# A change to a kernel

A Trainium2 kernel in raw Bass. Each change is traced through the code before it is run; then its result is given, and at the end why.

## The inputs

From the reference program:

~~~python
D_MODEL = 1024
BATCH = 1
SEQ = 512
DEPTH = 1
ATT_HEADS = 8
ATT_KV_HEADS = 2
ATT_HEAD_DIM = 64
ROT_DIM = ATT_HEAD_DIM // 4
ROPE_THETA = 500000.0
WINDOW = 128
ATT_BLOCK = 128
HG_HEADS = 4
HG_DIM = 128
HG_CHUNK = 64
ATT_WIDTH = ATT_HEADS * ATT_HEAD_DIM
KV_WIDTH = ATT_KV_HEADS * ATT_HEAD_DIM
HG_WIDTH = HG_HEADS * HG_DIM
MIX_WIDTH = ATT_WIDTH + HG_WIDTH
IN_SIZES = (ATT_WIDTH, KV_WIDTH, KV_WIDTH, HG_WIDTH, HG_WIDTH, HG_WIDTH, HG_WIDTH, HG_WIDTH)
IN_WIDTH = ATT_WIDTH + 2 * KV_WIDTH + 5 * HG_WIDTH
D_FF = 2816
FFN_RES_WEIGHT = 0.5
EPS = 1e-6
NEG_INF = -1e30
kernel_name = "hymba_swa_hgrn2_macaron_encoder"
_drawn_inputs = setup_inputs
def setup_inputs(seed: int = 0) -> dict:
    key = jax.random.key(seed)
    ks = jax.random.split(key, 24)
    f32 = jnp.float32
    def w(k, shape, fan_in):
        return jax.random.normal(k, shape, f32) * (fan_in ** -0.5)
    def gain(k, shape):
        return 1.0 + 0.02 * jax.random.normal(k, shape, f32)
    return {
        "x": jax.random.normal(ks[0], (BATCH, SEQ, D_MODEL), f32),
        "ffn1_pre_norm": gain(ks[1], (DEPTH, D_MODEL)),
        "ffn1_post_norm": gain(ks[2], (DEPTH, D_MODEL)),
        "ffn1_w_gate": w(ks[3], (DEPTH, D_MODEL, D_FF), D_MODEL),
        "ffn1_w_up": w(ks[4], (DEPTH, D_MODEL, D_FF), D_MODEL),
        "ffn1_w_down": w(ks[5], (DEPTH, D_FF, D_MODEL), D_FF),
        "mix_pre_norm": gain(ks[6], (DEPTH, D_MODEL)),
        "mix_post_norm": gain(ks[7], (DEPTH, D_MODEL)),
        "w_in": w(ks[8], (DEPTH, D_MODEL, IN_WIDTH), D_MODEL),
        "attn_sink": 0.5 * jax.random.normal(ks[9], (DEPTH, ATT_HEADS), f32),
        "attn_out_norm": gain(ks[10], (DEPTH, ATT_WIDTH)),
        "hgrn_lb_fwd": 0.1 * jax.random.normal(ks[11], (DEPTH + 1, HG_WIDTH), f32),
        "hgrn_lb_bwd": 0.1 * jax.random.normal(ks[12], (DEPTH + 1, HG_WIDTH), f32),
        "hgrn_out_norm": gain(ks[13], (DEPTH, HG_DIM)),
        "w_out": w(ks[14], (DEPTH, MIX_WIDTH, D_MODEL), MIX_WIDTH),
        "ffn2_pre_norm": gain(ks[15], (DEPTH, D_MODEL)),
        "ffn2_post_norm": gain(ks[16], (DEPTH, D_MODEL)),
        "ffn2_w_gate": w(ks[17], (DEPTH, D_MODEL, D_FF), D_MODEL),
        "ffn2_w_up": w(ks[18], (DEPTH, D_MODEL, D_FF), D_MODEL),
        "ffn2_w_down": w(ks[19], (DEPTH, D_FF, D_MODEL), D_FF),
    }
def setup_inputs(seed=0):
    import zlib
    import numpy as np
    out = dict(_drawn_inputs(seed))
    spreads = {}
    factors = {'ffn1_pre_norm': 3.014,
     'ffn1_post_norm': 4.543,
     'mix_post_norm': 11.357,
     'attn_sink': 8.0,
     'attn_out_norm': 55.595,
     'hgrn_lb_fwd': 153.344,
     'hgrn_lb_bwd': 32.487,
     'hgrn_out_norm': 95.633,
     'ffn2_pre_norm': 19.771,
     'ffn2_post_norm': 121.066}
    for name, (base, spread) in spreads.items():
        noise = np.random.default_rng([zlib.crc32(name.encode()), seed]).standard_normal(out[name].shape)
        drawn = base * np.exp(spread * noise) if base else spread * noise
        out[name] = __import__('jax').numpy.asarray(drawn.astype(out[name].dtype))
    for name, factor in factors.items():
        out[name] = (out[name] * factor).astype(out[name].dtype)
    return out
~~~

## The kernel

This version passes the check below. Parts that the changes do not touch are left out, as marked.

~~~python
import numpy as np
import concourse.bass as bass
from concourse import mybir
from contextlib import ExitStack
P = 128
TOK = 512
D = 1024
F = 2816
KD = D // P
KF = F // P
KP = KF // 2
TT = TOK // P
HQ, HKV, DH = 8, 2, 64
G = HQ // HKV
NH = 4
ROT = 16
THETA = 500000.0
WINDOW = 128
EPS = 1e-6
SCALE = DH ** -0.5
NSLOT = 4
TAIL = 4
BIG = 8e30
# ... lines 24 to 29 left out
SRING = 3
# ... lines 31 to 35 left out
MIX_UNITS = 26
OUT = MIX + MIX_UNITS
# ... lines 38 to 44 left out
def mixer_beats():
    counts = (3,) * 10 + (2,) + (1, 1, 1, 1, 1, 2, 1, 1, 1, 1, 1) + (0, 2, 1, 2, 1, 1, 1, 1, 1, 1, 1) + (1, 2, 1, 2, 1, 2, 1, 2, 0, 0, 0)
    parts = [(n, p) for n in range(4 + 3, MIX_UNITS) for p in range(4)]
    return parts[:8], [[parts.pop(8) for _ in range(c)] for c in counts]
# ... lines 49 to 56 left out
    out += [("y", 3, h, c) for h in range(2) for c in range(TT)]
    return out
def host_tables():
    pos = np.arange(TOK, dtype=np.float32)
    half = ROT // 2
    inv = np.exp(np.float32(-np.log(THETA)) * np.arange(half, dtype=np.float32) * np.float32(2.0 / ROT)).astype(np.float32)
# ... lines 63 to 76 stand in the diff
    band = np.where(np.abs(k - q) <= WINDOW, 0.0, -BIG).astype(np.float32)
    levels = []
    s = np.arange(P)
    for lv in range(7):
        h = 1 << lv
        m = np.zeros((P, 2, TT, P // (2 * h), h), np.float32)
        for side in range(2):
            for b in range(P // (2 * h)):
                hit = (s // (2 * h) == b) & ((s // h) % 2 != side)
# ... lines 86 to 92 stand in the diff
def encoder_layer(nc, io, out):
    fp32, f32r, u8 = mybir.dt.float32, mybir.dt.float32r, mybir.dt.uint8
    ALU, ACT, AX = mybir.AluOpType, mybir.ActivationFunctionType, mybir.AxisListType
    ctx = ExitStack()
    with ctx:
        def sb(name, shape, dt=fp32, to=ctx):
            return to.enter_context(nc.sbuf_tensor(name, shape, dt))
        def sem(name):
            return ctx.enter_context(nc.semaphore(name))
# ... lines 102 to 108 left out
        ident = sb("ident", [P, P])
# ... lines 110 to 115 left out
        WH, WL = sb("WH", [P, NSLOT, SLOT], f32r), sb("WL", [P, NSLOT, SLOT], f32r)
        TMP = sb("TMP", [P, 2, TOK])
        SQ = sb("SQ", [P, 2, TOK])
        SQX = sb("SQX", [P, 2, TOK])
        AT01 = sb("AT01", [P, 2, TOK])
        XH = sb("XH", [P, KD, TOK], f32r)
        with nc.sbuf_tensor("YB", [P, KD, TOK], fp32) as YB:
            pass
        XL = sb("XL", [P, KD, TOK], f32r)
        ps = [ctx.enter_context(nc.psum_tensor(f"ps{b}", [P, 512], fp32)) for b in range(8)]
        BC = ps[7]
        def place(*wanted):
# ... lines 128 to 139 stand in the diff
            ("at_OS", [P, 8 * K], fp32), ("GP2", [P, 2, TOK], fp32), ("GQ2", [P, 2, TOK], fp32), ("at_kT", [P, 10 * K], fp32),
            ("ELb", [P, 2, SLOT], f32r))
        _, S = place(("to_S", [P, 83 * K + K // 2], fp32), ("S", [P, SRING, 3 * P], fp32))
        EH, EL = ([x[:, b, :] for x in pair for b in range(2)] for pair in ((EHa, EHb), (ELa, ELb)))
        KZ = (kT, kT1)
        PT = TMP
        AT = [AT01[:, 0, :], AT01[:, 1, :], GT[:, 0, :], GT[:, 1, :]]
        GTREE = (GT, SQ)
        HG = [Qh[:, 0, :]] + [W[:, 0, h, :] for h in range(1, NH)]
        GP, GQ = {1: TMP, 2: GP2, 3: TMP}, {1: SQ, 2: GQ2}
# ... lines 150 to 152 left out
        m8, nm8, l8, e8, r8 = ([small[:, 48 + 16 * n + 8 * b:56 + 16 * n + 8 * b] for b in range(2)] for n in range(5))
        oss, oroot, orr = (small[:, 128 + 16 * n:144 + 16 * n] for n in range(3))
        ass, aroot, arr = (small[:, 176 + 4 * n:180 + 4 * n] for n in range(3))
        raw_full = [sem(f"raw_full{s}") for s in range(NSLOT)]
        hi_done, lo_done = sem("hi_done"), sem("lo_done")
# ... lines 158 to 164 stand in the diff
        y_ready, squared, z_done, y_summed, root_y = (sem(n) for n in ("y_ready", "squared", "z_done", "y_summed", "root_y"))
        x_ready, root_x, xhat_ready, x_turned, xh_ready, xl_ready = (
            sem(n) for n in ("x_ready", "root_x", "xhat_ready", "x_turned", "xh_ready", "xl_ready"))
        gate_sig, gate_taken, up_scaled, h_ready = (sem(n) for n in ("gate_sig", "gate_taken", "up_scaled", "h_ready"))
        vchain, pchain = sem("vchain"), sem("pchain")
        wide_ready, wide_sig, wide_taken = (sem(n) for n in ("wide_ready", "wide_sig", "wide_taken"))
        proj_taken, proj_sig, decay_done = sem("proj_taken"), sem("proj_sig"), sem("decay_done")
        query_tanh = sem("query_tanh")
        keys_grown, keys_mixed = sem("keys_grown"), sem("keys_mixed")
# ... lines 174 to 180 stand in the diff
        s_ready, s_max, s_exp, s_soft, nm_ready, e_ready = (
            sem(n) for n in ("s_ready", "s_max", "s_exp", "s_soft", "nm_ready", "e_ready"))
        pt_ready, pt_even, pt_odd, att_pv_done, att_copied = (
            sem(n) for n in ("pt_ready", "pt_even", "pt_odd", "att_pv_done", "att_copied"))
        aroot_ready, att_mixed = sem("aroot_ready"), sem("att_mixed")
        turned_a, turned_o, o_gated, mixh_a, mixh_o, mixl_a, mixl_o = (
            sem(n) for n in ("turned_a", "turned_o", "o_gated", "mixh_a", "mixh_o", "mixl_a", "mixl_o"))
        stored = sem("stored")
        w_of = {s: (io[f"ffn{s}_w_gate"][0].rearrange("(k p) f -> p k f", p=P),
                    io[f"ffn{s}_w_up"][0].rearrange("(k p) f -> p k f", p=P),
                    io[f"ffn{s}_w_down"][0].rearrange("(k p) f -> p k f", p=P)) for s in (1, 2)}
        w_in = io["w_in"][0].rearrange("(k p) f -> p k f", p=P)
# ... lines 193 to 199 stand in the diff
        GATES = [n for n, u in enumerate(MIXU) if u[0] == "gate"]
        COPIED = [n for n, u in enumerate(MIXU) if u[0] in ("k", "v", "q")]
        SQUARES = squares()
        def bank_of(n):
            i = NARROW.index(n)
            return i % 4 if i < 12 else i % 2
        def before_in_bank(n):
            return [m for m in NARROW if m < n and bank_of(m) == bank_of(n)][-1:]
        def item_at(beat):
            return beat - ATT_BEAT
        def att_item(i):
# ... lines 211 to 216 stand in the diff
        def copied_count(i):
            return i // 2 + 1
        def chunk(c):
            return slice(c * P, (c + 1) * P)
        def half_k(h):
            return slice(4 * h, 4 * h + 4)
        def y_bank(s, c, h):
            return ps[(4, 2, 6, 4)[c] + h] if s == 2 else ps[(0 if h else 4) + c]
        def z_count(s, c, h):
            return 8 * (s - 1) + (2 * c + h if s == 2 else 4 * h + c) + 1
        def square_count(*what):
            return SQUARES.index(what) + 1
        def half_count(s, c, h):
            return 8 * s + 2 * c + h + 1
        def turn_bank(s, c, h):
            return y_bank(s, c, h) if s else ps[(2 if c == 1 else 4) + h]
# ... lines 233 to 246 left out
        def whole_decay(h, lv):
            if lv == 0:
                return Fg[:, h % 2, :, :]
            return GTREE[h % 2][:, :, GOFF[lv]:GOFF[lv] + (TOK >> lv)]
# ... lines 251 to 254 left out
        def _(sp):
            def load(n, quarter, src):
                if n >= NSLOT:
                    sp.wait_ge(lo_done, quarter * NSLOT + (n - NSLOT + 1))
                nk = src.shape[1]
                dst = raw[:, n % NSLOT, 0:nk * src.shape[2]].rearrange("p (k f) -> p k f", k=nk)
                sp.dma_start(dst, src).then_inc(raw_full[n % NSLOT], 16)
            def load_pair(n, j):
                sp.wait_ge(lo_done, n - NSLOT + 1)
                dst = raw[:, n % NSLOT, :].rearrange("p (k s d) -> p s k d", k=KD, s=HKV)
                for s, full in enumerate((raw_full[n % NSLOT], second_full[j])):
                    c = C_Q + (s * G + j) * DH
                    sp.dma_start(dst[:, s], w_in[:, :, c:c + DH]).then_inc(full, 16)
            def load_x(c):
                sp.dma_start(X[:, c, :], io["x"][0, chunk(c), :]).then_inc(x_in[c], 16)
            def norm_weights(to, name):
                sp.dma_start(to[:, :, :], io[name][0].partition_broadcast(P).rearrange("p (h f) -> p h f", h=2)).then_inc(weights_in, 16)
            def load_ffn(s, first):
# ... lines 273 to 277 left out
                with sp.Fori(0, KF // 2 - 1) as i:
                    for b in range(NSLOT):
                        load(first + NSLOT + b, i, (gate, up)[b % 2][:, :, bass.ds(i * (2 * P) + (2 + b // 2) * P, P)])
                for h in range(2):
                    for u in range(KP):
                        load(first + N_UP + KP * h + u, 0, down[:, 2 * u:2 * u + 2, h * TOK:(h + 1) * TOK])
                        if (h, u) == (0, KP - 1):
                            sp.wait_ge(h_ready, KF * s)
                            norm_weights(TMP, f"ffn{s}_post_norm")
                            if s == 1:
                                norm_weights(SQ, "mix_pre_norm")
            sp.dma_start(ident[:, :], io["t_square"][:, 0:P]).then_inc(ident_in, 16)
            load_x(0)
            load_x(1)
            load_ffn(1, FFN1)
            for u, unit in enumerate(MIXU):
                if u == NSLOT:
# ... lines 295 to 302 stand in the diff
                elif unit[0] == "hi":
                    load(MIX + u, 0, w_in[:, unit[1]:unit[1] + 2, C_HI:C_HI + 4 * P])
                elif unit[0] == "gate":
                    load(MIX + u, 0, w_in[:, :, C_HG + unit[1] * P:C_HG + (unit[1] + 1) * P])
                else:
                    c = (C_HQ, C_HFF, C_HFB)[unit[2]] + unit[1] * P if unit[0] == "head" else {"k": C_K, "v": C_V}[unit[0]]
# ... lines 309 to 311 left out
            sp.wait_ge(pv_done, NH)
            sp.wait_ge(s_ready, ITEMS)
# ... lines 314 to 316 left out
            for c in range(TT):
                for h in range(2):
                    sp.wait_ge(x_ready, 16 + 2 * c + h + 1)
                    f = slice(h * TOK, (h + 1) * TOK)
                    sp.dma_start(out[0, chunk(c), f], X[:, c, f]).then_inc(stored, 16)
            sp.wait_ge(stored, 8 * 16)
        @block.gpsimd
        def _(pool):
# ... lines 325 to 337 left out
            def lo_by_parts(n):
                pool.wait_ge(hi_done, n + 1)
                s = n % NSLOT
                for p in range(4):
                    f = slice(p * (SLOT // 4), (p + 1) * (SLOT // 4))
                    ins = pool.tensor_tensor(WL[:, s, f], raw[:, s, f], WH[:, s, f].bitcast(fp32), ALU.subtract)
                ins.then_inc(lo_done, 1)
            def query_gate(h, d):
# ... lines 346 to 350 left out
                pool.tensor_tensor(W[:, b, (Q_F, Q_B)[d], :], Qh[:, b, :], Fg[:, b, d, :], ALU.mult).then_inc(gated, 1)
            def key_sum(h):
# ... lines 353 to 356 left out
                pool.tensor_tensor(KS[:, b, :], W[:, b, K_B, :], W[:, b, K_F, :], ALU.add).then_inc(base_ready, 1)
            def decay_tree(h):
# ... lines 359 to 361 left out
                for lv in range(7):
# ... lines 363 to 365 left out
                    pool.tensor_tensor(whole_decay(h, lv + 1), g[:, :, :, 0], g[:, :, :, 1], ALU.mult).then_inc(tree_grown, 1)
            lo_ffn(FFN1)
            for u in range(MIX_UNITS + 4):
                lo_by_parts(MIX + u)
                made = MIXU[u - 3] if 3 <= u < MIX_UNITS + 3 else ("none",)
# ... lines 371 to 380 left out
        def _(act):
            def hi(n, quarter=0):
                act.wait_ge(raw_full[n % NSLOT], turns(n, quarter) * 16)
                if MIX <= n < OUT and MIXU[n - MIX][0] == "q":
                    act.wait_ge(second_full[MIXU[n - MIX][1]], 16)
                s, to = n % NSLOT, WH[:, n % NSLOT, :]
                if OUT + 4 <= n < FFN2:
                    act.wait_ge(pv_done, NH)
                    to = EH[n - OUT - 4]
# ... lines 390 to 393 left out
                nc.scalar.activation(to, raw[:, s, :], ACT.Copy).then_inc(hi_done, 1)
# ... lines 395 to 403 left out
            def square(to, source, scale, total, *what):
# ... lines 405 to 407 left out
                nc.scalar.activation(to, source, ACT.Square, scale=scale, accum_out=total).then_inc(squared, 1)
# ... lines 409 to 431 left out
            def ffn(f, first):
                preload(ACT.Sigmoid)
                def sig(used, a):
                    act.wait_ge(unit_used, used)
                    nc.scalar.activation(SQX[:, a, :], ps[2 * a][:, :], ACT.Sigmoid).then_inc(gate_sig, 1)
# ... lines 437 to 452 left out
            act.dma_start(TMP[0:1, :, :], io["ffn1_pre_norm"].rearrange("o (h f) -> o h f", h=2)).then_inc(row_in, 16)
            for name in ("hgrn_lb_fwd", "hgrn_lb_bwd"):
                act.dma_start(vec_rows[row:row + 2 * NH, :], io[name].rearrange("r (h p) -> (r h) p", p=P)).then_inc(const_in, 16)
                row += 2 * NH
            act.dma_start(sink[:, :], io["attn_sink"][0].partition_broadcast(P)).then_inc(const_in, 16)
            act.dma_start(vec_rows[4 * NH:NV, :], io["hgrn_out_norm"]).then_inc(const_in, 16)
# ... lines 459 to 501 left out
            def wide_sigmoid(c):
# ... lines 503 to 510 left out
                nc.scalar.activation(SQX[:, c % 2, :], ps[c][:, :], ACT.Sigmoid).then_inc(wide_sig, 1)
            def mix_keys(h, lv):
# ... lines 513 to 520 left out
                half = 1 << lv
                w = W[:, h % 2, K_F, :]
                ap = [w.ap[0], [2 * half, TOK // (2 * half)], [TOK + half, 2], [1, half]]
                mixed = KM[:, lv % 2, :]
                to = mixed.rearrange("p (b s j) -> p b s j", s=2, j=half) if half > 1 else mixed.rearrange("p (b s) -> p b s", s=2)
                nc.scalar.activation(to, bass.AP(w.tensor, w.offset, ap[:3] if half == 1 else ap), ACT.Copy).then_inc(keys_mixed, 1)
            def head_sigmoid(n):
                h, t = MIXU[n][1:]
                act.wait_ge(unit_used, MIX + n + 1)
                if t == 0:
                    q = Qh[:, h % 2, :]
                    nc.scalar.activation(q, ps[bank_of(n)][:, :], ACT.Tanh, scale=0.5).then_inc(query_tanh, 1)
                    act.wait_ge(query_tanh, h + 1)
                    nc.scalar.activation(q, q, ACT.Identity, bias=half_one[:, :], scale=0.5).then_inc(proj_sig, 1)
                else:
                    f, at = Fg[:, h % 2, t - 1, :], 4 * (t - 1) + h
                    nc.scalar.activation(f, ps[bank_of(n)][:, :], ACT.Tanh, scale=0.5).then_inc(proj_sig, 1)
# ... lines 538 to 542 left out
                    nc.scalar.activation(W[:, h % 2, (K_F, K_B)[t - 1], :], f, ACT.Identity, bias=ones[:, :], scale=-1.0)\
                        .then_inc(decay_done, 1)
            for c in range(TT - 1):
                wide_sigmoid(c)
            ahead(MIX + 6)
            wide_sigmoid(TT - 1)
# ... lines 549 to 554 stand in the diff
                if h:
                    act.wait_ge(out_gate_ready, h)
                else:
                    act.wait_ge(squared, square_count("a", 1))
                nc.scalar.activation(SQX[:, 0, :], ps[bank_of(n)][:, :], ACT.Tanh, scale=0.5).then_inc(out_gate_sig, 1)
            def copy_scores(h, g):
# ... lines 561 to 563 left out
                w = slice(0, 2 * P if g == 10 else TOK)
                nc.scalar.activation(SX[:, g - 8, w], ps[4 + (11 * h + g) % 2][:, w], ACT.Copy).then_inc(scores_copied, 1)
            def take_values(h):
                act.wait_ge(pv_done, h + 1)
                if h < NH - 1:
                    nc.scalar.activation(OS[:, :, chunk(h)], BC[:, :].rearrange("p (c v) -> p c v", c=TT), ACT.Copy).then_inc(o_copied, 1)
# ... lines 570 to 573 left out
                nc.scalar.activation(SQX[:, 1, :], BC[:, :], ACT.Square).then_inc(o_squared, 1)
# ... lines 575 to 594 left out
            def root_att(c):
                act.wait_ge(squared, square_count("a", c))
                nc.scalar.activation(aroot[:, c:c + 1], ass[:, c:c + 1], ACT.Sqrt, bias=eps[:, :], scale=1.0 / (HQ * DH))\
                    .then_inc(aroot_ready, 1)
            def high_att(c):
                act.wait_ge(turned_a, c + 1)
                act.wait_ge(unit_used, OUT)
                nc.scalar.activation(XH[:, 0:4, chunk(c)], turned_bank("a", c)[:, :].rearrange("p (k t) -> p k t", k=4),
# ... lines 603 to 612 left out
                    head_sigmoid(n)
            for k in range(BEATS):
                h, g = divmod(k, 11)
                i = item_at(k)
                if g < 7:
# ... lines 618 to 623 stand in the diff
                if k == ROOT_BEAT:
                    root_o(0, 3)
                    root_att(0)
                    root_att(1)
                if k == HIGH_BEAT:
                    high_att(0)
                for n in MADE[k]:
                    at = n + 1
                    if MIXU[n][0] == "head":
                        head_sigmoid(n)
                    elif MIXU[n][0] == "gate":
# ... lines 635 to 679 left out
        def _(pe):
            def three(dst, s, k, xh, xl, first, last):
# ... lines 682 to 684 left out
                return nc.tensor.matmul(dst, WL[:, s, w], xh, start=False, stop=last)
            def three_rows(dst, xh, xl, wh, wl, first, last):
                nc.tensor.matmul(dst, xh, wh, start=first, stop=False)
                nc.tensor.matmul(dst, xl, wh, start=False, stop=False)
                return nc.tensor.matmul(dst, xh, wl, start=False, stop=last)
# ... lines 690 to 719 left out
            def first_units(f, first):
# ... lines 721 to 723 left out
                for part in range(2):
                    t = slice(part * 2 * P, (part + 1) * 2 * P)
                    for u in range(NSLOT):
# ... lines 727 to 738 left out
                        elif not f and u < 2:
                            turn(s, 2 + u)
                            if u:
                                pe.wait_ge(const_in, CONST_IN)
                                nc.tensor.transpose(ps[6][:, 0:NV], vec_rows[:, :], ident[0:NV, 0:NV]).then_inc(vecs_turned, 1)
# ... lines 744 to 784 left out
            for h in range(2):
                mm = nc.tensor.matmul(ps[6 + h][:, :], SQ[0:1, 0, 0:P], TMP[0:1, h, :], start=True, stop=True)
# ... lines 787 to 792 left out
            def wide(n, k0, cs, last):
                s = n % NSLOT
                for c in cs:
                    for kk in range(2):
                        k, w = k0 + kk, slice(kk * TOK, (kk + 1) * TOK)
                        mm = three_rows(ps[c][:, :], XH[:, k, chunk(c)], XL[:, k, chunk(c)], WH[:, s, w], WL[:, s, w], not k, k == KD - 1)
                    if k == KD - 1 and c < last:
# ... lines 800 to 802 left out
            def level_queries(h, lv, c):
                half = 1 << lv
                a = W[:, h % 2, Q_B, c * P:(c + 1) * P]
                return bass.AP(a.tensor, a.offset, [a.ap[0], [(Q_F - Q_B) * TOK + half, 2], [2 * half, P // (2 * half)], [1, half]])
            def scores(h, g):
# ... lines 808 to 814 left out
                to = ps[4 + n % 2]
# ... lines 816 to 823 left out
                if g == 0:
                    for c in range(TT):
                        mm = nc.tensor.matmul(to[:, chunk(c)], KS[:, b, chunk(c)], Qh[:, b, chunk(c)], start=True, stop=True)
                elif g < 8:
                    sides = to[:, :].rearrange("p (s c t) -> p c s t", s=2, c=TT)
                    for c in range(TT):
                        mm = nc.tensor.matmul(sides[:, c], KM[:, (g - 1) % 2, chunk(c)], level_queries(h, g - 1, c), start=True, stop=True)
                elif g == 8:
                    for c in range(TT):
                        o = c ^ 1
                        fwd = o > c
                        mm = nc.tensor.matmul(to[:, chunk(c)], W[:, b, K_F if fwd else K_B, chunk(c)],
                                              W[:, b, Q_F if fwd else Q_B, chunk(o)], start=True, stop=True)
                elif g == 9:
                    for c in range(TT):
                        mm = nc.tensor.transpose(to[:, chunk(c)], W[:, b, K_F if c < 2 else K_B, chunk(c)], ident[:, :])
                else:
                    pe.wait_ge(scores_copied, 3 * h + 2)
                    for c in range(TT):
                        mm = nc.tensor.matmul(to[:, chunk(c // 2)], SX[:, 1, chunk(c)], V[:, c, chunk(h)],
                                              start=not c % 2, stop=c % 2 == 1)
                mm.then_inc(scores_ready, 1)
            def values(h):
                pe.wait_ge(scores_masked, 8 * h + 8)
                pe.wait_ge(scores_copied, 3 * h + 3)
                pe.wait_ge(va_ready, 1)
# ... lines 850 to 852 left out
                for t in range(TT):
                    ahead = t < 2
                    nc.tensor.matmul(BC[:, chunk(t)], SD[:, h % 2, chunk(t)], V[:, t, chunk(h)], start=True, stop=False)
                    nc.tensor.matmul(BC[:, chunk(t)], SX[:, 0, chunk(t ^ 1)], V[:, t ^ 1, chunk(h)], start=False, stop=False)
                    mm = nc.tensor.matmul(BC[:, chunk(t)], W[:, h % 2, Q_B if ahead else Q_F, chunk(t)], SX[:, 2, chunk(ahead)],
                                          start=False, stop=True)
                mm.then_inc(pv_done, 1)
            def turn_unit(n):
# ... lines 861 to 876 stand in the diff
                    pe.wait_ge(wide_taken, NARROW.index(n) + 1)
                elif earlier[0] in HEADED:
                    pe.wait_ge(proj_sig, HEADED.index(earlier[0]) + 1)
                elif earlier[0] in GATES:
                    pe.wait_ge(out_gate_ready, GATES.index(earlier[0]) + 1)
                else:
                    pe.wait_ge(proj_taken, COPIED.index(earlier[0]) + 1)
# ... lines 884 to 895 left out
            for n in range(4, 7):
                bank_free(n)
                whole(MIX + n, 0, ps[bank_of(n)])
            def att_score(i):
                b, n = divmod(i, HQ)
                k0, nk = keys_at(b)
                j, kv = n // 2, n % 2
                if i:
                    pe.wait_ge(s_max, i)
                else:
                    pe.wait_ge(proj_taken, len(COPIED))
                if i < HQ:
                    pe.wait_ge(rope_done, 2 + j)
                nc.tensor.matmul(ps[2][:, 0:nk * P], qT[:, j, chunk(b)], KZ[kv][:, k0 * P:(k0 + nk) * P],
                                 start=True, stop=True).then_inc(s_ready, 1)
            def att_turn(i):
# ... lines 912 to 915 left out
                for c in range(nk):
                    mm = nc.tensor.transpose(ps[3][:, chunk(c)], S[:, i % SRING, chunk(c)], ident[:, :])
                mm.then_inc(pt_ready, 1)
            def att_values(i):
# ... lines 920 to 922 left out
                j, kv = n // 2, n % 2
                if b and not n:
                    pe.wait_ge(att_copied, b)
                head = kv * G + j
                for c in range(nk):
                    mm = nc.tensor.matmul(ps[6][:, head * DH:(head + 1) * DH], PT[:, i % 2, chunk(c)],
                                          VA[:, k0 + c, kv * DH:(kv + 1) * DH], start=not c, stop=c == nk - 1)
                mm.then_inc(att_pv_done, 1)
            def turn_att(c):
# ... lines 932 to 940 left out
                for t in range(4):
                    mm = nc.tensor.transpose(turned_bank("a", c)[:, chunk(t)], AT[c][:, chunk(t)], ident[:, :])
                mm.then_inc(turned_a, 1)
            def turn_o(h):
# ... lines 945 to 953 left out
                for c in range(TT):
                    mm = nc.tensor.transpose(turned_bank("o", h)[:, chunk(c)], OS[:, c, chunk(h)], ident[:, :])
                mm.then_inc(turned_o, 1)
            def out_tile(c, n):
# ... lines 958 to 974 left out
                for h in range(2):
                    f = slice(h * TOK, (h + 1) * TOK)
                    mm = three_rows(y_bank(2, c, h)[:, :], XH[:, n, chunk(c)], XL[:, n, chunk(c)], wh[:, f], wl[:, f], not n, n == KD - 1)
# ... lines 978 to 981 left out
            def part(n, p):
                if not p:
                    bank_free(n)
                quarter_unit(MIX + n, ps[bank_of(n)], p)
            for n, p in FIRST:
                part(n, p)
            for k in range(BEATS):
                i = item_at(k)
                if k == 10:
                    pe.wait_ge(wide_taken, TT)
                scores(*divmod(k, 11))
# ... lines 993 to 999 stand in the diff
                if k and not k % 11:
                    values(k // 11 - 1)
                if att_item(i - 1):
                    att_turn(i - 1)
                if att_item(i - 2):
# ... lines 1005 to 1041 left out
        def _(dve):
            steps = [0]
            def step(ins):
                ins.then_inc(vchain, 1)
                steps[0] += 1
                dve.wait_ge(vchain, steps[0])
            def scale_y(s, c, h):
# ... lines 1049 to 1054 left out
                nc.vector.tensor_tensor(y, y, GP[s][:, h, :].rearrange(four, k=4),
                                        ALU.mult).then_inc(z_done, 1)
            def sum_y(s, c):
                a = 1.0 if s == 2 else 4.0
                dve.wait_ge(squared, square_count("y", s, 0, c))
                nc.vector.tensor_scalar(stats[:, s, MST, c:c + 1], stats[:, s, MS0, c:c + 1], a, a * EPS, ALU.mult, ALU.add).then_inc(y_summed, 1)
            def add_y(s, c):
                dve.wait_ge(root_y, 4 * (s - 1) + c + 1)
                step(nc.vector.reciprocal(stats[:, s, R_Y, c:c + 1], stats[:, s, ROOT_Y, c:c + 1]))
                for h in range(2):
                    dve.wait_ge(z_done, z_count(s, c, h))
                    four = "p (k t) -> p k t"
                    row = X[:, c, h * TOK:(h + 1) * TOK].rearrange(four, k=4)
                    z = y_bank(s, c, h)[:, :].rearrange(four, k=4)
                    nc.vector.scalar_tensor_tensor(out=row, in0=z, scalar=stats[:, s, R_Y, c:c + 1], in1=row,
                                                   op0=ALU.mult, op1=ALU.add).then_inc(x_ready, 1)
            def normed(s, c):
                dve.wait_ge(root_x, 4 * s + c + 1)
                step(nc.vector.reciprocal(stats[:, s, R_X, c:c + 1], stats[:, s, ROOT_X, c:c + 1]))
                for h in range(2):
# ... lines 1075 to 1077 left out
                    by = GQ[s][:, h, :] if s else ps[6 + h][:, :]
                    nc.vector.scalar_tensor_tensor(out=YB[:, half_k(h), chunk(c)],
                                                   in0=X[:, c, h * TOK:(h + 1) * TOK].rearrange(four, k=4),
                                                   scalar=stats[:, s, R_X, c:c + 1], in1=by.rearrange(four, k=4),
                                                   op0=ALU.mult, op1=ALU.mult).then_inc(xhat_ready, 1)
            def split_low(s, c):
                for h in range(2):
                    dve.wait_ge(xh_ready, half_count(s, c, h))
                    nc.vector.tensor_tensor(XL[:, half_k(h), chunk(c)], turn_bank(s, c, h)[:, :].rearrange("p (k t) -> p k t", k=4),
                                            XH[:, half_k(h), chunk(c)].bitcast(fp32), ALU.subtract).then_inc(xl_ready, 1)
            def ffn(f, first):
                hh, hl = hid[f]
                base = steps[0]
                with dve.Fori(0, KF // 2) as i:
                    for a in range(2):
# ... lines 1093 to 1095 left out
                        nc.vector.tensor_tensor(TMP[:, a, :], ps[2 * a][:, :], SQX[:, a, :], ALU.mult).then_inc(gate_taken, 1)
                        dve.wait_ge(gate_taken, n)
                        dve.wait_ge(unit_used, i * NSLOT + (first + 2 * a + 2))
                        nc.vector.tensor_tensor(SQ[:, a, :], ps[2 * a + 1][:, :], TMP[:, a, :], ALU.mult).then_inc(up_scaled, 1)
# ... lines 1100 to 1121 left out
            step(nc.vector.tensor_copy(vecs[:, :], ps[6][:, 0:NV]))
            dve.wait_ge(const_in, CONST_IN)
            nc.vector.tensor_scalar(sink_less[:, :], sink[:, :], -1.0, None, ALU.mult)
            step(nc.vector.tensor_tensor(lbm.rearrange("p (d h) -> p d h", d=2), lbr[:, :, 0, :], lbr[:, :, 1, :], ALU.max))
# ... lines 1126 to 1129 left out
            step(nc.vector.tensor_tensor(lbs.rearrange("p (d h) -> p d h", d=2), lbr[:, :, 0, :], lbr[:, :, 1, :], ALU.add))
            step(nc.vector.reciprocal(lbs, lbs))
            step(nc.vector.tensor_tensor(lb.rearrange("p (d h) -> p d h", d=2), lbr[:, :, 0, :],
                                         lbs.rearrange("p (d h) -> p d h", d=2), ALU.mult))
            nc.vector.tensor_scalar(reach, lb, -0.5, 0.5, ALU.mult, ALU.add)
            nc.vector.tensor_scalar(hgn, hgn, 0.5, None, ALU.mult)
            step(nc.vector.tensor_scalar(middle, lb, 0.5, 0.5, ALU.mult, ALU.add))
# ... lines 1137 to 1153 left out
            def copy_unit(n):
                j = COPIED.index(n)
                dve.wait_ge(unit_used, MIX + n + 1)
                if j >= 2:
                    last = COPIED[j - 2]
# ... lines 1159 to 1165 stand in the diff
                dve.wait_ge(decay_done, 4 * h + 4)
                if h >= 2:
                    dve.wait_ge(pv_done, h - 1)
                nc.vector.tensor_tensor(KS[:, b, :], W[:, b, K_B, :], W[:, b, K_F, :], ALU.add).then_inc(base_ready, 1)
            def halves(h, lv, a, side, step):
                half = 1 << lv
                w = W[:, h % 2, a, :]
                ap = [w.ap[0], [TOK + (half if step > 0 else -half), 2], [2 * half, TOK // (2 * half)], [1, half]]
                return bass.AP(w.tensor, w.offset + side * half, ap[:3] if half == 1 else ap)
            def totals(h, lv, side, step):
                g = whole_decay(h, lv)
                half = 1 << lv
                ap = [g.ap[0], [g.ap[1][0] + step, 2], [2, TOK // (2 * half)], [0, half]]
                return bass.AP(g.tensor, g.offset + side, ap[:3] if half == 1 else ap)
            def grow(h, lv):
# ... lines 1181 to 1192 left out
                nc.vector.tensor_tensor(k, k, totals(h, lv, 1, -1), ALU.mult).then_inc(keys_grown, 1)
# ... lines 1194 to 1196 left out
                nc.vector.tensor_tensor(q, q, totals(h, lv, 0, 1), ALU.mult).then_inc(tree_ready, 1)
            def diagonal(h):
# ... lines 1199 to 1201 left out
                nc.vector.tensor_tensor(SD[:, h % 2, :].rearrange("p (c t) -> p c t", c=TT),
                                        ps[4 + 11 * h % 2][:, :].rearrange("p (c t) -> p c t", c=TT),
                                        ident[:, :].unsqueeze(1).broadcast_to([P, TT, P]), ALU.mult).then_inc(scores_masked, 1)
            def take_level(h, lv):
                half = 1 << lv
                dve.wait_ge(scores_masked, 8 * h + 1 + lv)
                nc.vector.copy_predicated(SD[:, h % 2, :].rearrange("p (b s j) -> p s b j", s=2, j=half), masks[:, lv, :],
                                          ps[4 + (11 * h + 1 + lv) % 2][:, :]).then_inc(scores_masked, 1)
            def wide_values():
                for c in range(TT):
                    dve.wait_ge(wide_sig, c + 1)
                    nc.vector.tensor_tensor(V[:, c, :], ps[c][:, :], SQX[:, c % 2, :], ALU.mult).then_inc(wide_taken, 1)
            def turned(n):
                if MIXU[n][0] == "v":
                    dve.wait_ge(va_turned, 1)
                    nc.vector.tensor_copy(VA[:, :, :], BC[:, :].rearrange("p (c d) -> p c d", c=TT)).then_inc(va_ready, 1)
# ... lines 1218 to 1227 stand in the diff
                low, high = slice(0, DH), slice(DH, P)
                step(nc.vector.tensor_tensor(kT1[high, :], kT[high, :], SQX[high, 0, :], ALU.add))
                nc.vector.tensor_tensor(kT[low, :], kT[low, :], SQX[low, 0, :], ALU.add)
                nc.vector.memset(kT1[low, :], 0.0)
                nc.vector.memset(kT[high, :], 0.0).then_inc(rope_done, 1)
            def out_gate(n):
                h = MIXU[n][1]
# ... lines 1235 to 1237 left out
                nc.vector.scalar_tensor_tensor(out=HG[h], in0=SQX[:, 0, :], scalar=1.0, in1=ps[bank_of(n)][:, :],
                                               op0=ALU.add, op1=ALU.mult).then_inc(out_gate_ready, 1)
            def by_pair(x):
                return x.rearrange("p (j s) -> p j s", s=HKV)
            def att_max(i):
# ... lines 1243 to 1249 left out
                nc.vector.tensor_tensor_reduce(out=S[:, i % SRING, 0:w], in0=ps[2][:, 0:w], in1=band[:, at:at + w], scale=1.0, scalar=-3e38,
# ... lines 1251 to 1253 left out
                nc.vector.tensor_scalar(nm8[e][:, n:n + 1], m8[e][:, n:n + 1], -SCALE, sink_less[:, head:head + 1], ALU.mult,
                                        ALU.min).then_inc(nm_ready, 1)
                if n == HQ - 1:
                    dve.wait_ge(nm_ready, i + 1)
                    sk = sink[:, :].rearrange("p (s j) -> p j s", s=HKV)
                    nc.vector.tensor_tensor(by_pair(e8[e]), sk, by_pair(nm8[e]), ALU.add).then_inc(e_ready, 1)
            def copy_weights(i):
# ... lines 1261 to 1264 left out
                nc.vector.tensor_copy(PT[:, i % 2, w], ps[3][:, w]).then_inc((pt_even, pt_odd)[i % 2], 1)
            def weights_sum(b):
# ... lines 1267 to 1269 left out
                step(nc.vector.tensor_tensor(r8[e], l8[e], e8[e], ALU.add))
                step(nc.vector.reciprocal(r8[e], r8[e]))
            def take_attention(b):
# ... lines 1273 to 1277 left out
                by = r8[e].rearrange("p (j s) -> p s j", s=HKV).unsqueeze(3).broadcast_to([P, HKV, G, DH])
                nc.vector.tensor_tensor(AT[b].rearrange(heads, s=HKV, j=G), ps[6][:, :].rearrange(heads, s=HKV, j=G), by,
                                        ALU.mult).then_inc(att_copied, 1)
            def mix_attention(c):
                dve.wait_ge(aroot_ready, c + 1)
                step(nc.vector.reciprocal(arr[:, c:c + 1], aroot[:, c:c + 1]))
                nc.vector.scalar_tensor_tensor(out=AT[c], in0=AT[c], scalar=arr[:, c:c + 1], in1=AG[:, :],
                                               op0=ALU.mult, op1=ALU.mult).then_inc(att_mixed, 1)
# ... lines 1286 to 1288 left out
            def invert_o(h0, h1):
                dve.wait_ge(oroot_ready, 2 if h0 else 1)
                w = slice(TT * h0, TT * h1)
                step(nc.vector.reciprocal(orr[:, w], oroot[:, w]))
            def scale_o(h):
                o = OS[:, :, chunk(h)]
                if h < NH - 1:
                    dve.wait_ge(o_copied, h + 1)
                source = o if h < NH - 1 else BC[:, :].rearrange("p (c v) -> p c v", c=TT)
                nc.vector.tensor_tensor(o, source, orr[:, TT * h:TT * (h + 1)].unsqueeze(2).broadcast_to([P, TT, P]),
                                        ALU.mult).then_inc(o_scaled, 1)
            def gate_o(h):
                dve.wait_ge(turned_o, h + 1)
                t = turned_bank("o", h)[:, :]
                nc.vector.scalar_tensor_tensor(out=t, in0=t, scalar=hgn, in1=HG[h], op0=ALU.mult, op1=ALU.mult).then_inc(o_gated, 1)
            def low_o(h):
                dve.wait_ge(mixh_o, h + 1)
                nc.vector.tensor_tensor(XL[:, 4 + h, :], turned_bank("o", h)[:, :], XH[:, 4 + h, :].bitcast(fp32), ALU.subtract)\
                    .then_inc(mixl_o, 1)
            def low_att(c):
# ... lines 1309 to 1314 stand in the diff
            for k in range(BEATS):
                h, g = divmod(k, 11)
                i = item_at(k)
                if att_item(i - 2):
                    copy_weights(i - 2)
                if g == 0:
                    diagonal(h)
                elif g < 8:
                    grow(h, g - 1)
                    take_level(h, g - 1)
                elif g == 8:
# ... lines 1326 to 1333 stand in the diff
                if att_item(i - 2) and (i - 2) % HQ == HQ - 1:
                    weights_sum((i - 2) // HQ)
                for n in MADE[k - 1]:
                    if n in COPIED:
                        copy_unit(n)
                    elif n in GATES:
# ... lines 1340 to 1398 left out
def kernel(**inputs):
# ... lines 1400 to 1402 left out
    arrays = {name: np.ascontiguousarray(a) for name, a in inputs.items()}
    arrays.update(host_tables())
    io = {name: nc.dram_tensor(name, a.shape, mybir.dt.from_np(a.dtype), kind="ExternalInput").ap() for name, a in arrays.items()}
    out = nc.dram_tensor("out", (1, TOK, D), mybir.dt.float32, kind="ExternalOutput").ap()
    encoder_layer(nc, io, out)
    r = run_bass_kernel_spmd(nc, [arrays], core_ids=[0])
    return r.results[0]["out"]
~~~

## The check

Each version is built for the chip and then run in the instruction-level simulator with its race detector on. The run must end, and the outputs must be finite and agree with the reference within bounds. A version can fail by a data race, a semaphore race, a deadlock, NaN or inf, wrong values, a read of memory that it has not written, or a refusal by the build. The simulator fills memory that was never written with NaN and refuses most reads of bytes that still belong to an earlier tile.

## Change 1, to the kernel above

~~~diff
--- before.py
+++ after.py
@@ -63,14 +63,11 @@
     ang = (pos[:, None] * inv[None, :]).astype(np.float32).astype(np.float64)
     cos = np.ones((P, TOK), np.float32)
     sin = np.zeros((P, TOK), np.float32)
-    swap = np.zeros((P, P), np.float32)
     for s in range(2):
         for d in range(half):
             a, b = s * DH + d, s * DH + half + d
             cos[a] = cos[b] = np.cos(ang[:, d])
-            sin[a] = sin[b] = np.sin(ang[:, d])
-            swap[b, a] = -1.0
-            swap[a, b] = 1.0
+            sin[a], sin[b] = -np.sin(ang[:, d]), np.sin(ang[:, d])
     ident = np.eye(P, dtype=np.float32)
     q = np.arange(P)[:, None]
     k = np.arange(3 * P)[None, :] - P
@@ -86,7 +83,7 @@
                 m[:, side, :, b, :] = hit[:, None, None]
         levels.append(m.reshape(P, TOK))
     return {
-        "t_square": np.ascontiguousarray(np.concatenate([ident, swap, band], 1)),
+        "t_square": np.ascontiguousarray(np.concatenate([ident, band], 1)),
         "t_rope": np.ascontiguousarray(np.concatenate([cos, sin], 1)),
         "t_mask": np.ascontiguousarray(np.stack(levels, 1).astype(np.uint8)),
     }
@@ -128,12 +125,12 @@
             with ExitStack() as region:
                 return [region.enter_context(nc.sbuf_tensor(n, s, d)) for n, s, d in wanted]
         hid = [place((f"hh{f}", [P, KF, TOK], f32r), (f"hl{f}", [P, KF, TOK], f32r)) for f in (1, 2)]
-        V, W, Fg, OS, qT, kT, VA, AG, GT, Qh, KS, SD, SX, KM, masks, rope, swap, band, kT1 = place(
+        V, W, Fg, OS, qT, kT, VA, AG, GT, Qh, KS, SD, SX, KM, masks, rope, _, band, kT1 = place(
             ("V", [P, TT, TOK], fp32), ("W", [P, 2, 4, TOK], fp32), ("Fg", [P, 2, 2, TOK], fp32),
             ("OS", [P, TT, TOK], fp32), ("qT", [P, G, TOK], fp32), ("kT", [P, TOK], fp32), ("VA", [P, TT, P], fp32),
             ("AG", [P, TOK], fp32), ("GT", [P, 2, TOK], fp32), ("Qh", [P, 2, TOK], fp32), ("KS", [P, 2, TOK], fp32),
             ("SD", [P, 2, TOK], fp32), ("SX", [P, 3, TOK], fp32), ("KM", [P, 2, TOK], fp32), ("masks", [P, 7, TOK], u8),
-            ("rope", [P, 2, TOK], fp32), ("swap", [P, P], fp32), ("band", [P, 3 * P], fp32), ("kT1", [P, TOK], fp32))
+            ("rope", [P, 2, TOK], fp32), ("rope_pad", [P, P], fp32), ("band", [P, 3 * P], fp32), ("kT1", [P, TOK], fp32))
         K = 256
         EHa, _, EHb, ELa, _, GP2, GQ2, _, ELb = place(
             ("EHa", [P, 2, SLOT], f32r), ("at_G", [P, 8 * K], fp32), ("EHb", [P, 2, SLOT], f32r), ("ELa", [P, 2, SLOT], f32r),
@@ -158,7 +155,7 @@
         unit_used = sem("unit_used")
         second_full = [sem(f"second_full{j}") for j in range(G)]
         const_in, mix_in, x_in = sem("const_in"), sem("mix_in"), [sem(f"x_in{c}") for c in range(TT)]
-        CONST_IN, MIX_IN = 4 * 16, 5 * 16
+        CONST_IN, MIX_IN = 4 * 16, 4 * 16
         ident_in, set_up, row_in, row_spread = (sem(n) for n in ("ident_in", "set_up", "row_in", "row_spread"))
         weights_in = sem("weights_in")
         vecs_turned, lb_max, lb_exp = (sem(n) for n in ("vecs_turned", "lb_max", "lb_exp"))
@@ -174,7 +171,8 @@
         base_ready, gated, tree_ready = sem("base_ready"), sem("gated"), sem("tree_ready")
         scores_ready, scores_masked, scores_copied = sem("scores_ready"), sem("scores_masked"), sem("scores_copied")
         pv_done, o_copied = sem("pv_done"), sem("o_copied")
-        rot_ready, rope_done, va_turned, va_ready = (sem(n) for n in ("rot_ready", "rope_done", "va_turned", "va_ready"))
+        rot_in, rope_done, va_turned, va_ready = (sem(n) for n in ("rot_in", "rope_done", "va_turned", "va_ready"))
+        ROT_IN = 4 * 16
         o_squared, osq, oroot_ready, o_scaled, tree_grown = (
             sem(n) for n in ("o_squared", "osq", "oroot_ready", "o_scaled", "tree_grown"))
         out_gate_sig, out_gate_ready = sem("out_gate_sig"), sem("out_gate_ready")
@@ -193,7 +191,7 @@
         w_out = io["w_out"][0].rearrange("(k p) f -> p k f", p=P)
         MIXU = mixer_units()
         FIRST, BEAT = mixer_beats()
-        MADE = [[n for n, p in parts if p == 3] for parts in BEAT] + [[], []]
+        MADE = [[n for n, p in parts if p == 3] for parts in BEAT] + [[], [], []]
         NARROW = [n for n, u in enumerate(MIXU) if u[0] != "hi"]
         TURNED = [n for n, u in enumerate(MIXU) if u[0] in ("k", "q")]
         HEADED = [n for n, u in enumerate(MIXU) if u[0] == "head"]
@@ -211,6 +209,8 @@
             return 0 <= i < ITEMS
         def keys_at(b):
             return max(b - 1, 0), 3 if 0 < b < TT - 1 else 2
+        def rope_home(n):
+            return kT[:, :] if MIXU[n][0] == "k" else qT[:, MIXU[n][1], :]
         def turned_bank(kind, n):
             return ps[{"a": (0, 0, 0, 1), "o": (1, 0, 1, 1)}[kind][n]]
         TURN_BEAT, HIGH_BEAT, ROOT_BEAT = 42, 43, 37
@@ -295,8 +295,7 @@
                     sp.wait_ge(unit_used, MIX)
                     sp.dma_start(masks[:, :, :], io["t_mask"]).then_inc(mix_in, 16)
                     sp.dma_start(rope[:, :, :], io["t_rope"].rearrange("p (a t) -> p a t", a=2)).then_inc(mix_in, 16)
-                    sp.dma_start(swap[:, :], io["t_square"][:, P:2 * P]).then_inc(mix_in, 16)
-                    sp.dma_start(band[:, :], io["t_square"][:, 2 * P:5 * P]).then_inc(mix_in, 16)
+                    sp.dma_start(band[:, :], io["t_square"][:, P:4 * P]).then_inc(mix_in, 16)
                     sp.dma_start(AG[:, :], io["attn_out_norm"][0].partition_broadcast(P)).then_inc(mix_in, 16)
                 if unit[0] == "q":
                     load_pair(MIX + u, unit[1])
@@ -549,6 +548,14 @@
             for n in range(4, 7):
                 ahead(MIX + n + 3)
                 head_sigmoid(n)
+            def swap_rows(n):
+                j = COPIED.index(n)
+                act.wait_ge(proj_taken, j + 1)
+                to, half = rope_home(n), ROT // 2
+                for kv in range(HKV):
+                    for s in range(2):
+                        a, b = kv * DH + s * half, kv * DH + (1 - s) * half
+                        act.dma_start(to[a:a + half, :], TMP[b:b + half, j % 2, :]).then_inc(rot_in, 16)
             def out_gate_sigmoid(n):
                 h = MIXU[n][1]
                 act.wait_ge(unit_used, MIX + n + 1)
@@ -618,6 +625,9 @@
                     mix_keys(h, g)
                 elif g >= 8:
                     copy_scores(h, g)
+                for n in MADE[k - 2]:
+                    if n in TURNED:
+                        swap_rows(n)
                 ahead(MIX + min(at + 3, MIX_UNITS + 3))
                 if att_item(i):
                     exp(i)
@@ -861,16 +871,9 @@
                 j = COPIED.index(n)
                 pe.wait_ge(proj_taken, j + 1)
                 tmp = TMP[:, j % 2, :]
-                if MIXU[n][0] == "v":
-                    for c in range(TT):
-                        mm = nc.tensor.transpose(BC[:, chunk(c)], tmp[:, chunk(c)], ident[:, :])
-                    mm.then_inc(va_turned, 1)
-                else:
-                    r = TURNED.index(n)
-                    pe.wait_ge(mix_in, MIX_IN)
-                    if r:
-                        pe.wait_ge(rope_done, r)
-                    nc.tensor.matmul(ps[6][:, :], swap[:, :], tmp, start=True, stop=True).then_inc(rot_ready, 1)
+                for c in range(TT):
+                    mm = nc.tensor.transpose(BC[:, chunk(c)], tmp[:, chunk(c)], ident[:, :])
+                mm.then_inc(va_turned, 1)
             def bank_free(n):
                 earlier = before_in_bank(n)
                 if not earlier:
@@ -993,7 +996,7 @@
                 if att_item(i):
                     att_score(i)
                 for n in MADE[k - 2]:
-                    if n in COPIED:
+                    if MIXU[n][0] == "v":
                         turn_unit(n)
                 for n, p in BEAT[k]:
                     part(n, p)
@@ -1159,7 +1162,7 @@
                     if MIXU[last][0] == "v":
                         dve.wait_ge(va_turned, 1)
                     else:
-                        dve.wait_ge(rot_ready, TURNED.index(last) + 1)
+                        dve.wait_ge(rot_in, ROT_IN * (TURNED.index(last) + 1))
                 nc.vector.tensor_copy(TMP[:, j % 2, :], ps[bank_of(n)][:, :]).then_inc(proj_taken, 1)
             def key_sum(h):
                 b = h % 2
@@ -1218,10 +1221,10 @@
                     return
                 j = COPIED.index(n)
                 dve.wait_ge(proj_taken, j + 1)
-                to = kT[:, :] if MIXU[n][0] == "k" else qT[:, MIXU[n][1], :]
+                to = rope_home(n)
                 step(nc.vector.tensor_tensor(SQX[:, 0, :], TMP[:, j % 2, :], rope[:, 0, :], ALU.mult))
-                dve.wait_ge(rot_ready, TURNED.index(n) + 1)
-                step(nc.vector.tensor_tensor(to, ps[6][:, :], rope[:, 1, :], ALU.mult))
+                dve.wait_ge(rot_in, ROT_IN * (TURNED.index(n) + 1))
+                step(nc.vector.tensor_tensor(to, to, rope[:, 1, :], ALU.mult))
                 if MIXU[n][0] == "q":
                     nc.vector.tensor_tensor(to, to, SQX[:, 0, :], ALU.add).then_inc(rope_done, 1)
                     return
@@ -1309,6 +1312,8 @@
                 dve.wait_ge(mixh_a, c + 1)
                 nc.vector.tensor_tensor(XL[:, 0:4, chunk(c)], turned_bank("a", c)[:, :].rearrange("p (k t) -> p k t", k=4),
                                         XH[:, 0:4, chunk(c)].bitcast(fp32), ALU.subtract).then_inc(mixl_a, 1)
+            nc.vector.memset(qT[:, :, :], 0.0)
+            nc.vector.memset(kT[:, :], 0.0)
             wide_values()
             key_sum(0)
             dve.wait_ge(mix_in, MIX_IN)
@@ -1326,8 +1331,11 @@
                     grow(h, 7)
                 if att_item(i - 3) and (i - 3) % HQ == HQ - 1:
                     take_attention((i - 3) // HQ)
+                for n in MADE[k - 3]:
+                    if n in TURNED:
+                        turned(n)
                 for n in MADE[k - 2]:
-                    if n in COPIED:
+                    if MIXU[n][0] == "v":
                         turned(n)
                 if att_item(i):
                     att_max(i)
~~~

### Trace

1. Hunks in order.
- `host_tables`: `swap` goes; `sin[a]` becomes negative; `t_square` becomes ident plus band.
- `place`: `swap` becomes `rope_pad`, same shape.
- `MIX_IN` goes from 5·16 to 4·16.
- Semaphore `rot_ready` becomes `rot_in`, with `ROT_IN = 64`.
- `MADE` gets a third empty tail entry.
- `rope_home` names the kT or qT destination.
- SP: the swap load goes and the band columns move.
- ACT: new `swap_rows`, four DMAs from TMP to kT/qT, called for `MADE[k - 2]`.
- PE: the rotation matmul into ps[6] goes; `turn_unit` serves only v.
- DVE: `copy_unit` waits on `rot_in`; `turned` multiplies `to` in place; two memsets are added; k and q units are turned at `MADE[k - 3]`.

2. Tables and counts. t_square is 128 + 384 = 512 columns, and `P:4 * P` is the 384 of band. The mix_in DMAs are masks, rope, band and AG: four, so 64. The rotation should give x[a]cos − x[b]sin in row a and x[b]cos + x[a]sin in row b. `swap_rows` puts TMP rows b into rows a and the reverse, and sin carries −, +. The values agree. Rows that no DMA writes hold the memset zero, and sin is 0 there.

3. Are the 16-row blocks right? half = 8, so for kv = 0 the pairs are (0,8) and (8,0), and for kv = 1 (64,72) and (72,64). Each DMA moves 8 partitions by 512 fp32 between equal shapes, SBUF to SBUF, on the ACT queue. No cast or accumulate is involved, so the HWDGE path takes it.

4. Do the memsets precede the DMAs? The memsets sit on DVE before `wide_values()`. `swap_rows` waits `proj_taken >= j + 1`, raised by a later DVE `tensor_copy`. The Trainium skill's PSUM page calls VectorE's queue strict FIFO, and the raising copy starts many instructions after the memsets, with semaphore waits met in between. The region also held hidden tiles of the first feed-forward layer; the DVE's earlier `add_y` work consumes y banks made by matmuls that read them, though its call site is left out. No failure is visible here.

5. When is each unit made? `parts` starts at n = 7; the first 8 parts (units 7 and 8) are FIRST. The cumulative counts after beats 0 to 10 are 3, 6, 9, 12, 15, 18, 21, 24, 27, 30, 32. Unit n ends at 4(n − 8): unit 9 at beat 1, 10 at 2, 11 at 3, 12 at 5, 13 at 6, 14 at 7, 15 at 9, 16 at 10. Later ones: 17 at 14, 18 at 17, 19 at 21, 20 at 25, 21 at 28, and 22 to 25 at 32, 35, 38 and 40.

6. Which are the k, v and q units? `mixer_units` is left out, but 26 units are 4 hi, 12 head, 4 gate and 6 copied. Units 4 to 6 are passed to `head_sigmoid`. Units 7 and 8 are absent from MADE, so a copied unit there would never reach `copy_unit` through the printed loop. Head 2 is wanted at beat 22 and head 3 at beat 33, which fits units 16 to 18 and 19 to 21, then gates 22 to 25. That places the six copied units at 10 to 15, beats 2, 3, 5, 6, 7, 9. Five of them are turned.

7. Is there a stall from the later turning? `turned` for the last unit falls on DVE beat 12, and `copy_unit` for j waits only for j − 2. With beats 2 and 5, the unit of beat 5 is copied on DVE beat 6, while the swap of the beat-2 unit is issued on ACT beat 4. `att_score` waits `rope_done >= 2 + j`, with one q per two items; ATT_BEAT is not printed. `MADE[k - 3]` at k = 0 is `MADE[-3]`, now empty. No cycle appears in the printed lines.

8. TMP reuse. `copy_unit` for j waits `rot_in >= 64 * (r + 1)` for the unit two places earlier, so its DMAs should have read TMP by then, provided that count stands for those DMAs. That depends on the next question.

9. Can increments of another unit meet a `rot_in` wait? Two units, both turned, at adjacent beats b and b + 1. DVE copies them at beats b + 1 and b + 2 (`MADE[k - 1]`). ACT issues the swaps at ACT beats b + 2 and b + 3. DVE waits for the first at beat b + 3, in `turned`. So the second unit's `proj_taken` rises on DVE before the first unit's `rot_in` wait executes; nothing on ACT waits on `rot_in` or `rope_done` between the two swaps in the printed lines.

10. Might another ACT wait give the order? Take b = 5. The second swap comes in ACT beat 8, after `copy_scores(0, 8)`, which by its source needs the scores PE makes in beat 8. That PE product reuses the bank of beat 6. Nothing there plainly requires DVE's `turned` of beat 8. For b = 2, `mix_keys(0, 5)` needs the keys grown on DVE in beat 5, but `grow` stands before `turned` in the beat. The wait heads of these functions are left out; what they consume asks for nothing later.

11. With numbers: say r = 1 is made at beat 5 and r = 2 at beat 6. DVE waits `rot_in >= 128`. ACT may already have eight DMAs in flight, raising up to 128 beyond the 64 of r = 0. Each DMA has 8 partitions, so k = 8: 8 of its 16 are written at once. The four DMAs of r = 2 can supply 32 early, while data of r = 1 is still landing. The Trainium skill's DMA page gives exactly this case: two DMAs in flight sharing a semaphore let a count pass before the first has landed, and completion is not FIFO per issuing engine.

12. Does the place of v avoid adjacency? Among beats 2, 3, 5, 6, 7, 9, dropping 3 leaves 5, 6, 7; dropping 6 leaves 2, 3; dropping any other leaves a gap of one as well. No single drop separates all pairs. The removed PE line `pe.wait_ge(rope_done, r)` had serialised the rotations; no replacement stands on ACT.

13. Weighing. Table, counts, sizes and signs hold. The first fault met is the shared `rot_in`: a wait for one unit's four DMAs can be satisfied by the next unit's increments. The resulting early read of qT or overwrite of TMP would be a data race behind it, but the semaphore is the cause. The unseen unit order is the main doubt. The forecast is a semaphore race on `rot_in`.

Verdict before the run: it fails with a semaphore race (chance of passing: 13 in 100).

### Result

The version failed with a semaphore race.

~~~text
SemaphoreRace: DVE (I-5597) waits for semaphore $159 rot_in >= 128, which can be met by Activation (I-1097) (incremented it to 80), Activation (I-1098) (incremented it to 96), Activation (I-1099) (incremented it to 112), Activation (I-1100) (incremented it to 128) and also by Activation (I-1107) (incremented it to 144), Activation (I-1108) (incremented it to 160), Activation (I-1109) (incremented it to 176), Activation (I-1110) (incremented it to 192): on hardware the wait may pass after either.
~~~

## Trying a fix

Step 11 found this fault. Its `rot_in >= 128` is DVE I-5597's wait; Activation I-1097 to I-1100 are the counted DMAs of r = 1, and I-1107 to I-1110, up to 192, those of r = 2. Each turned unit needs its own semaphore.

~~~diff
--- before.py
+++ after.py
@@ -172,5 +172,6 @@
         scores_ready, scores_masked, scores_copied = sem("scores_ready"), sem("scores_masked"), sem("scores_copied")
         pv_done, o_copied = sem("pv_done"), sem("o_copied")
-        rot_in, rope_done, va_turned, va_ready = (sem(n) for n in ("rot_in", "rope_done", "va_turned", "va_ready"))
+        rot_in = [sem(f"rot_in{r}") for r in range(1 + G)]
+        rope_done, va_turned, va_ready = (sem(n) for n in ("rope_done", "va_turned", "va_ready"))
         ROT_IN = 4 * 16
         o_squared, osq, oroot_ready, o_scaled, tree_grown = (
@@ -556,5 +557,5 @@
                     for s in range(2):
                         a, b = kv * DH + s * half, kv * DH + (1 - s) * half
-                        act.dma_start(to[a:a + half, :], TMP[b:b + half, j % 2, :]).then_inc(rot_in, 16)
+                        act.dma_start(to[a:a + half, :], TMP[b:b + half, j % 2, :]).then_inc(rot_in[TURNED.index(n)], 16)
             def out_gate_sigmoid(n):
                 h = MIXU[n][1]
@@ -1163,5 +1164,5 @@
                         dve.wait_ge(va_turned, 1)
                     else:
-                        dve.wait_ge(rot_in, ROT_IN * (TURNED.index(last) + 1))
+                        dve.wait_ge(rot_in[TURNED.index(last)], ROT_IN)
                 nc.vector.tensor_copy(TMP[:, j % 2, :], ps[bank_of(n)][:, :]).then_inc(proj_taken, 1)
             def key_sum(h):
@@ -1224,5 +1225,5 @@
                 to = rope_home(n)
                 step(nc.vector.tensor_tensor(SQX[:, 0, :], TMP[:, j % 2, :], rope[:, 0, :], ALU.mult))
-                dve.wait_ge(rot_in, ROT_IN * (TURNED.index(n) + 1))
+                dve.wait_ge(rot_in[TURNED.index(n)], ROT_IN)
                 step(nc.vector.tensor_tensor(to, to, rope[:, 1, :], ALU.mult))
                 if MIXU[n][0] == "q":
~~~

Each of the five semaphores receives exactly four increments of 16, and both DVE waits ask for all 64, so no other unit's DMA can meet them. Four more semaphores are used; the number $159 suggests room below 256, though the total is not printed. No new wait on ACT is added, so no cycle arises. A hidden race on the memsets of `qT` and `kT` over the first feed-forward region remains the main risk. Chance of passing: 85 in 100.

The patched version failed with a data race.

~~~text
RaceCondition: Single-core race (core 0)
WRITE(SQX) without proper synchronization with prior op READ(SQX) which is DVE instruction #212, but this WRITE is only synchronized with DVE instructions through #211.
Prior Instruction I-5599 : DVE TensorTensor wait:S[vchain]>=45 out=[dt.float32@qT_set:[[2048, 128], [1, 512]]] in=[dt.float32@qT_set:[[2048, 128], [1, 512]], dt.float32@SQX_set:[[1024, 128], [1, 512]]] op=AluOpType.add  update:S[rope_done]++1
Current Instruction I-5604 : DVE TensorTensor wait:S[proj_taken]>=4 out=[dt.float32@SQX_set:[[1024, 128], [1, 512]]] in=[dt.float32@TMP_set+512:[[1024, 128], [1, 512]], dt.float32@rope_set:[[1024, 128], [1, 512]]] op=AluOpType.mult  update:S[vchain]++1
~~~

### A second try, on top of the first

The `rot_in` race is gone; another fault that it hid now shows. DVE I-5599 (instruction #212) is the closing q add in `turned`; it reads `SQX[:, 0, :]` and raises `rope_done`. I-5604, the first multiply of the next `turned`, j = 3 by `proj_taken >= 4`, overwrites `SQX` with DVE known finished only through #211: no wait counts the add. The change to `MADE[k - 3]` set it off. Units made at beats 5 and 6 are now turned at beats 8 and 9. The repair must make each turning wait for the previous one. `rope_done` counts turnings in order, so waiting for `TURNED.index(n)` ahead of the multiply covers every pair.

~~~diff
--- before.py
+++ after.py
@@ -1224,4 +1224,5 @@
                 dve.wait_ge(proj_taken, j + 1)
                 to = rope_home(n)
+                dve.wait_ge(rope_done, TURNED.index(n))
                 step(nc.vector.tensor_tensor(SQX[:, 0, :], TMP[:, j % 2, :], rope[:, 0, :], ALU.mult))
                 dve.wait_ge(rot_in[TURNED.index(n)], ROT_IN)
~~~

The r-th turning waits for r increments, all raised by earlier DVE instructions, so the wait cannot block for good, and no later increment can precede it. The k unit raises `rope_done` on its last memset, behind its reads of `SQX`. For r = 0 the wait asks for zero, which is met at once. The other `TMP` and `kT` steps already wait through `vchain`. A further dependence that the later beat uncovered is the remaining risk. Chance of passing: 84 in 100.

The patched version passed the check.

The run confirms both mends together; the first was never run to the end alone, nor was the patched version run on a chip. Both faults are cured: rotations may still overlap, at the price of four more semaphores. A wait right after the q add would also do. The second try's beats 8 and 9 rest on the left-out `mixer_units`.

## Why change 1 failed

For a wait for at least a count that DMAs raise, an increment that it did not count is safe only when ordered after the wait or after the increments that were counted. The next unit's DMAs are ordered after neither, since `act.wait_ge(proj_taken, j + 1)` is ACT's only printed gate. Before the change PE's `pe.wait_ge(rope_done, r)` held each rotation back. The message names both groups of increments, and the Trainium skill's DMA page warns of DMAs in flight that share one semaphore.

A chip would be exposed: with 8 partitions, k = 8, so 8 of 16 arrive at once, and 64 + 32 + 32 = 128 before any data of the second unit lands (not run).

The second fault has its own rule: the check asks that an overwrite be ordered after the earlier read, even when one engine does both; here, with no drain between, a wait must cover an increment by the read or by a later compute instruction of the engine. The q add raises only `rope_done`, so a wait for a `vchain` increment raised before it does not cover it. What covered it before the change was the printed `dve.wait_ge(proj_taken, j + 1)`: the copy that it counts then stood behind the previous unit's add.

The trace in hindsight. The forecast was right about the first failure. Step 9 decided it by comparing the beat of the second `proj_taken` with that of the first `rot_in` wait, and step 11 gave the DMA rule and the numbers. The cumulative parts in step 5, the 64 per unit and the 32 early increments hold. Step 6 placed the copied units without the printed `mixer_units`, and step 10 rested on omitted wait heads; the result does not print the beats. The trace checked the reuse of `TMP` in step 8 but not that of `SQX[:, 0, :]` between two turnings, which the first try's run then showed.

To carry over. When a rotation moves from one engine's serialised matmuls to DMAs that count on one shared semaphore, check that the next group on that semaphore can be issued only after the earlier group's wait has passed, or after the increments which that wait counts have arrived; otherwise give each group its own semaphore. List the waits removed with the old instruction, here `pe.wait_ge(rope_done, r)`, and look for their replacement on the new issuing engine. When calls also move to a later beat, check again each scratch buffer that two successive calls share, here `SQX[:, 0, :]`: some wait or explicit drain must cover the last read before the next write, for instance a wait that counts that read or a later compute instruction of the same engine.
